# A change to a kernel

A Trainium2 kernel in Tile. Each change is traced through the code before it is run; then its result is given, and at the end why.

## The inputs

From the reference program:

~~~python
D_MODEL = 1024
BATCH = 1
SEQ = 256
DEPTH = 2
N_MIXERS = 2
N_POOL_LAYERS = (DEPTH + 1) // 2
N_ATTN_LAYERS = DEPTH // 2
ALPHA = (2.0 * DEPTH) ** 0.25
BETA = (8.0 * DEPTH) ** -0.25
LN_EPS = 1e-5
POOL_WINDOWS = (2, 4, 8, 16)
N_GROUPS = len(POOL_WINDOWS)
GROUP_W = D_MODEL // N_GROUPS
HEAD_DIM = 64
N_HEADS = D_MODEL // (2 * HEAD_DIM)
V_DIM = 2 * HEAD_DIM
D_ATTN = N_HEADS * V_DIM
Q_BLOCK = 128
NUM_BUCKETS = 32
MAX_EXACT = NUM_BUCKETS // 2
MAX_DISTANCE = 128
D_FF = ((int(math.ceil(8 * D_MODEL / 3)) + 255) // 256) * 256
DEPTH_2 = 1
N_HEADS_A = 8
N_HEADS_B = 8
D_A = N_HEADS_A * HEAD_DIM
D_B = N_HEADS_B * HEAD_DIM
N_IDX_HEADS = 8
IDX_DIM = 64
D_RNN = 512
N_RNN_BLOCKS = 8
RNN_BLOCK = D_RNN // N_RNN_BLOCKS
CONV_WIDTH = 4
LRU_C = 8.0
D_FF_2 = 4 * D_MODEL
MOBA_BLOCK = 256
MOBA_TOPK = 3
DSA_MAX_TOPK = 256
N_BUCKETS = 32
N_BRANCHES = 3
N_ATTN_HEADS = N_HEADS_A + N_HEADS_B
EPS = 1e-6
NEG = -1e30
D_IN = sum(IN_SPLITS)
_drawn_inputs = setup_inputs
def setup_inputs(seed=0):
    out = dict(first_inputs(seed))
    for name, value in second_inputs(seed + 1).items():
        if name != "x":
            out[name + "_2"] = value
    return out
def setup_inputs(seed=0):
    import zlib
    import numpy as np
    out = dict(_drawn_inputs(seed))
    spreads = {}
    factors = {'pool_scale': 4.373, 'subln_g': 5.042, 'b_r_2': 8.0, 'b_i_2': 6.576}
    for name, (base, spread) in spreads.items():
        noise = np.random.default_rng([zlib.crc32(name.encode()), seed]).standard_normal(out[name].shape)
        drawn = base * np.exp(spread * noise) if base else spread * noise
        out[name] = __import__('jax').numpy.asarray(drawn.astype(out[name].dtype))
    for name, factor in factors.items():
        out[name] = (out[name] * factor).astype(out[name].dtype)
    return out
~~~

## The kernel

This version passes the check below.

~~~python
import math
from contextlib import ExitStack
import numpy as np
import concourse.bass as bass
import concourse.tile as tile
from concourse import mybir
from concourse.masks import make_identity
from concourse._compat import with_exitstack
F32 = mybir.dt.float32
F32R = mybir.dt.float32r
AF = mybir.ActivationFunctionType
ALU = mybir.AluOpType
PSUM = bass.MemoryType.PSUM
P = 128
D = 1024
T = 256
KT = D // P
D_FF = 2816
D_FF_2 = 4096
ALPHA = 4.0 ** 0.25
LN_EPS = 1e-5
EPS = 1e-6
LAMBDA_INIT = 0.8 - 0.6 * math.exp(-0.3)
NEG = -1e30
MARK = -3e38
IDX_SCALE = (8 ** -0.5) * (64 ** -0.5)
GELU_C = math.sqrt(2.0 / math.pi)
WINDOWS = (2, 4, 8, 16)
NREL = 383
W_BUFS = 4
RAW_BUFS = 5
QA, KA, VA, QB, KB, VB, QI, KI, XC, YC, GT = 0, 512, 1024, 1536, 2048, 2560, 3072, 3584, 3656, 4168, 4680
MERGE = [(s[0], int(s[1])) for s in ("A0 A1 a0 a1 C0 C1 c0 c1 B0 B1 b0 A2 O0 b1 a2 C2 O1 c2 B2 b2 A3 a3 C3 c3 B3 b3 "
                                     "O2 O3").split()]
class Stream:
    def __init__(self, nc, pool, units, spare, spare_tile):
        self.nc, self.pool, self.units, self.spare, self.spare_tile = nc, pool, units, spare, spare_tile
        self.raw, self.w, self.pending, self.room = {}, {}, [], W_BUFS
        self.limit = 2 * len(units)
        self.aside = {}
        self.n_dma = self.n_high = self.n_low = self.n_used = 0
    def load(self, n=None):
        n = 2 * len(self.units) if n is None else n
        while self.n_dma < n:
            i = self.n_dma
            u, half = divmod(i, 2)
            n_k, f = self.units[u][1]
            if i not in self.aside:
                if sum(j not in self.aside for j in range(self.n_low, i)) == RAW_BUFS:
                    break
                self.raw[i] = [self.pool.tile([P, n_k // 2, f], F32, tag="raw", name=f"raw{i}", bufs=RAW_BUFS)]
                self.fetch(i)
            self.n_dma += 1
    def fetch(self, i):
        u, half = divmod(i, 2)
        srcs, (n_k, f) = self.units[u]
        n, k = f // len(srcs), half * (n_k // 2)
        for dst in self.raw[i]:
            for j, src in enumerate(srcs):
                self.nc.sync.dma_start(dst[:, :, j * n:(j + 1) * n], src[:, k:k + dst.shape[1]])
            k += dst.shape[1]
    def fetch_aside(self, i, pieces):
        self.aside[i] = self.raw[i] = pieces
        self.fetch(i)
    def high(self, force=False):
        i = self.n_high
        u, half = divmod(i, 2)
        if i >= self.n_dma or i >= self.limit and not force or not half and not self.room and u not in self.spare:
            return False
        n_k, f = self.units[u][1]
        if not half:
            self.w[u] = [], []
            if u in self.spare:
                self.tiles = [[self.spare_tile("bias", (n_k // 2, f)) for _ in range(2)],
                              [self.spare_tile("qk", (n_k // 4, f)) for _ in range(4)]]
            else:
                self.room -= 1
                self.tiles = [[self.pool.tile([P, n_k, f], F32R, tag=t, name=f"{t}{u}", bufs=W_BUFS)]
                              for t in ("wl", "wh")]
        lows, highs = ([t[:, k] for t in tiles for k in range(t.shape[1])] for tiles in self.tiles)
        r = slice(half * (n_k // 2), (half + 1) * (n_k // 2))
        self.w[u][0].extend(highs[r])
        self.w[u][1].extend(lows[r])
        if u in self.spare:
            hs, l = self.tiles[1][2 * half:2 * half + 2], self.tiles[0][half]
        else:
            hs, l = [self.tiles[1][0][:, r]], self.tiles[0][0][:, r]
        n = 0
        parts = []
        pieces = [raw[:, k:k + m] for raw in self.raw[i] for m in [min(raw.shape[1], hs[0].shape[1])]
                  for k in range(0, raw.shape[1], m)]
        if len(hs) < len(pieces):
            hs = [hs[0][:, k:k + 1] for k in range(n_k // 2)]
        for h, raw in zip(hs, pieces):
            self.nc.scalar.copy(h, raw)
            parts.append((l[:, n:n + h.shape[1]], raw, h.bitcast(F32)))
            n += h.shape[1]
        self.pending.append(parts)
        self.n_high += 1
        return True
    def low(self):
        for l, raw, h in self.pending.pop(0):
            self.nc.vector.tensor_sub(l, raw, h)
        del self.raw[self.n_low]
        self.n_low += 1
        self.load()
    def step(self):
        while self.n_low < self.n_high:
            self.low()
        two = self.room + self.n_high % 2 / 2 >= 1
        if self.high() and two:
            self.high()
    def need(self, u):
        while self.n_low < 2 * (u + 1):
            assert self.n_low < self.n_high or self.high(True), f"unit {u} has no room"
            self.low()
        return self.w[u]
    def take(self, n=1):
        self.n_used += n
        return list(range(self.n_used - n, self.n_used))
    def release(self, *us):
        self.room += sum(u not in self.spare for u in us)
class Side:
    def __init__(self, stream):
        self.active, self.stream = [], stream
    def add(self, gen, delay=0, after=(), first=False):
        self.active.insert(0 if first else len(self.active), [delay, gen, after])
        return gen
    def running(self, gens):
        return any(g in gens for _, g, _ in self.active)
    def tick(self, step=True):
        for e in list(self.active):
            if self.running(e[2]):
                continue
            if e[0]:
                e[0] -= 1
            elif next(e[1], self) is self:
                self.active.remove(e)
        if step:
            self.stream.step()
    def drain(self, *gens):
        while self.active if not gens else self.running(gens):
            self.tick()
@with_exitstack
def model_kernel(ctx: ExitStack, tc: tile.TileContext, a: dict, out: bass.AP, stop=None):
    nc = tc.nc
    sb = ctx.enter_context(tc.tile_pool(name="sb", bufs=1))
    ps = ctx.enter_context(tc.tile_pool(name="ps", bufs=1, space=PSUM))
    dr = ctx.enter_context(tc.tile_pool(name="dr", bufs=1, space=bass.MemoryType.DRAM))
    ctx.enter_context(tc.manual_schedule())
    uid = [0]
    BANKS = {"acc": 4, "mm": 2, "tr": 2}
    BUFS = {"rn": 8, "at": 6, "qk": 6, "gt": 4, "hh": 7, "hl": 7, "sm": 14, "bc": 4, "bias": 2}
    def nm(s):
        uid[0] += 1
        return f"{s}_{uid[0]}"
    def bank(tag):
        return ps.tile([P, 512], F32, tag=tag, name=nm(tag), bufs=BANKS[tag])
    def gen(tag="rn", shape=(512,), dt=F32):
        return sb.tile([P] + list(shape), dt, tag=tag, name=nm(tag), bufs=BUFS[tag])
    def small(n):
        return gen("sm", (n,))
    def flat(t_):
        return t_.rearrange("p a b -> p (a b)")
    def pair(b):
        return b.rearrange("p (j c) -> p j c", j=2)
    xs = [sb.tile([P, D], F32, name=f"x{t}") for t in range(2)]
    x2 = a["x"][0]
    band = [gen("qk", (2, 144)) for _ in range(2)], gen("qk", (4, P))
    load, load2 = nc.sync.dma_start, nc.scalar.dma_start
    for h in range(2):
        load2(band[0][h], a["c_band"][:, 2 * h:2 * h + 2, 0:144])
        load(xs[0][:, h * 512:(h + 1) * 512], x2[0:P, h * 512:(h + 1) * 512])
    def row(src, eng):
        t_ = gen("bc", (D,))
        eng.memset(t_, 0.0)
        load2(t_[0:P:32], bass.AP(src.tensor, src.offset, [[0, 4], [1, D]]))
        return t_
    pscale, ln_g = row(a["pool_scale"][0], nc.gpsimd), row(a["ln_mix_g"][0], nc.vector)
    def bcast(src, n=D):
        t_ = gen("bc", (n,))
        load(t_, bass.AP(src.tensor, src.offset, [[0, P], [1, n]]))
        return t_
    units = []
    def u_cols(w, c0, n=256):
        units.append(([w.rearrange("(k p) f -> p k f", p=P)[:, :, c0:c0 + n]], [w.shape[0] // P, n]))
    def u_wide(ws, c0):
        for h in range(2):
            units.append(([w.rearrange("(k p) f -> p k f", p=P)[:, 4 * h:4 * h + 4, c0:c0 + 512 // len(ws)] for w in ws],
                          [KT // 2, 512]))
    def u_rows(w, r0):
        units.append(([w[r0:r0 + 256].rearrange("(k p) f -> p k f", p=P)], [2, D]))
    spare = set()
    def u_spare(n):
        if n is not None:
            spare.add(len(units) + n)
    def u_ffn(mats, down, n_a):
        nch = down.shape[0] // 256
        for c in range(0, n_a, 2 // len(mats)):
            u_wide(mats, c * 256)
        for c in range(n_a, nch):
            for m in mats:
                u_cols(m, c * 256)
            if c == n_a:
                for j in range(n_a):
                    u_rows(down, j * 256)
            elif c > n_a:
                u_rows(down, (c - 1) * 256)
        u_rows(down, (nch - 1) * 256)
    u_ffn([a["w_gate"][0], a["w_up"][0]], a["w_down"][0], 2)
    u_spare(1)
    u_wide([a["w_qkv"][0]], 2048)
    u_cols(a["w_qkv"][0], 2048 + 512)
    for j in range(4):
        u_cols(a["w_qkv"][0], j * 256)
        u_cols(a["w_qkv"][0], 1024 + j * 256)
    u_cols(a["w_qkv"][0], 2048 + 768)
    for j in range(4):
        u_rows(a["w_o"][0], j * 256)
    u_spare(2)
    u_ffn([a["w_gate"][1], a["w_up"][1]], a["w_down"][1], 2)
    w_in = a["w_in_2"][0]
    u_spare(0)
    for c0 in (VA, VB):
        u_wide([w_in], c0)
    u_cols(w_in, KI, 72)
    for c0 in (QI, QI + 256, QA, KA, QA + 256, KA + 256, XC, XC + 256, YC, YC + 256, QB, KB, QB + 256, KB + 256):
        u_cols(w_in, c0)
    for what, j in MERGE:
        if what in "ABC":
            u_cols(w_in, GT + "ABC".index(what) * D + j * 256)
        elif what == "O":
            u_rows(a["w_o_2"][0], j * 256)
        else:
            u_cols(a[f"w_p{what}_2"][0], j * 256)
    u_spare(2)
    u_ffn([a["w_up_2"][0]], a["w_down_2"][0], 4)
    st = Stream(nc, sb, units, spare, lambda tag, shape: gen(tag, shape, F32R))
    pw = sb.tile([P, 8, 256], F32R, tag="wh", name="pw", bufs=W_BUFS).bitcast(F32)
    for h in range(2):
        load(pw[:, 4 * h:4 * h + 4], a["pool_w"][0, 2 * h:2 * h + 2].rearrange("g (k p) d -> p (g k) d", p=P))
    load(xs[1], x2[P:T])
    load(band[1], a["c_band"][:, :, 144:272])
    ln_gb = ln_g, bcast(a["ln_mix_b"][0])
    for i in (4, 5):
        st.fetch_aside(i, [gen("bias", (2, 512))])
    for i in (6, 7):
        st.fetch_aside(i, [gen("hl", (1, 512)) for _ in range(2)])
    w_whole = [w[:, k] for i in range(4, 8) for w in st.aside[i] for k in range(w.shape[1])]
    st.load()
    side = Side(st)
    ident = sb.tile([P, P], F32, name="ident")
    make_identity(nc, ident)
    for t_ in (pscale, ln_g):
        nc.vector.stream_shuffle(t_, t_, [0] * 32)
    mhalf = sb.tile([P, 1], F32, name="mhalf")
    nc.gpsimd.memset(mhalf, -0.5)
    one = sb.tile([P, 1], F32, name="one")
    nc.gpsimd.memset(one, 1.0)
    tiny = sb.tile([P, 1], F32, name="tiny")
    nc.gpsimd.memset(tiny, 1e-30)
    XTh = sb.tile([P, KT, T], F32R, name="XTh")
    XTl = sb.tile([P, KT, T], F32R, name="XTl")
    def split_from(src, h, l, scale=None):
        if scale is None:
            nc.scalar.copy(h, src)
            nc.vector.tensor_sub(l, src, h.bitcast(F32))
        else:
            nc.scalar.activation(h, src, AF.Copy if isinstance(scale, float) else AF.Identity, scale=scale)
            nc.vector.scalar_tensor_tensor(l, src, scale, h.bitcast(F32), op0=ALU.mult, op1=ALU.subtract)
    def mm3(o, lh, ll, rh, rl, first, last):
        nc.tensor.matmul(o, lhsT=lh, rhs=rh, start=first, stop=False)
        nc.tensor.matmul(o, lhsT=lh, rhs=rl, start=False, stop=False)
        nc.tensor.matmul(o, lhsT=ll, rhs=rh, start=False, stop=last)
    def proj_a(o, t, u, tick=True):
        wh, wl = st.need(u)
        s = slice(t * P, (t + 1) * P)
        for k in range(KT):
            mm3(o, XTh[:, k, s], XTl[:, k, s], wh[k], wl[k], k == 0, k == KT - 1)
        if t:
            st.release(u)
        if tick:
            side.tick()
    def proj_wide(o, t, u, h, middle=None):
        wh, wl = st.need(u)
        s = slice(t * P, (t + 1) * P)
        for k in range(KT // 2):
            if k == 2 and middle:
                middle()
            mm3(o, XTh[:, 4 * h + k, s], XTl[:, 4 * h + k, s], wh[k], wl[k], h == 0 and k == 0, h == 1 and k == 3)
        if t:
            st.release(u)
    def proj_b(u, xT=None, n=256):
        wh, wl = st.need(u)
        b = bank("mm")
        o = pair(b)
        nk = len(wh)
        for j in range((n + P - 1) // P):
            m = min(P, n - j * P)
            c = slice(j * P, j * P + m)
            for k in range(nk):
                x_h, x_l = (XTh[:, k], XTl[:, k]) if xT is None else (xT[k // 2][0][:, k % 2], xT[k // 2][1][:, k % 2])
                mm3(o[:m, j], wh[k][:, c], wl[k][:, c], x_h, x_l, k == 0, k == nk - 1)
            if xT is None and not j and n > P:
                side.tick()
        st.release(u)
        return b
    def down(acc, t, parts, first, last, halves=(0, 1), tick=True):
        s = slice(t * P, (t + 1) * P)
        for h in halves:
            c = slice(h * 512, (h + 1) * 512)
            for i, ((hh, hl), u) in enumerate(parts):
                wh, wl = st.need(u)
                for k in range(2):
                    mm3(acc[t][h], hh[:, k, s], hl[:, k, s], wh[k][:, c], wl[k][:, c],
                        first and i == 0 and k == 0, last and i == len(parts) - 1 and k == 1)
        if t and halves[-1]:
            st.release(*(u for _, u in parts))
        if tick:
            side.tick()
    def accs():
        return [[bank("acc") for _ in range(2)] for _ in range(2)]
    def hidden():
        return gen("hh", (2, 256), F32R), gen("hl", (2, 256), F32R)
    def rsqrt(v, eps=None):
        n = v.shape[-1]
        if eps is not None:
            r = small(n)
            nc.vector.tensor_scalar_add(r, v, eps)
            v = r
        r2 = small(n)
        nc.gpsimd.tensor_tensor(r2, v, mhalf.to_broadcast([P, n]) if n > 1 else mhalf, ALU.pow)
        return r2
    HALF = (slice(0, 512), slice(512, 1024))
    def x_transposed(src, t, h):
        b = bank("tr")
        for k in range(4):
            nc.tensor.transpose(b[:, k * P:(k + 1) * P], src[:, k * P:(k + 1) * P], ident)
        s = slice(t * P, (t + 1) * P)
        split_from(b.rearrange("p (k c) -> p k c", k=4), XTh[:, 4 * h:4 * h + 4, s], XTl[:, 4 * h:4 * h + 4, s])
    def square(x, acc_col, bias=0.0):
        nc.scalar.activation(gen(shape=(x.shape[-1],)), x, AF.Square, bias=bias, scale=1.0 / 32.0, accum_out=acc_col)
    def ln(t, acc, g, b, scale=None, between=(None,) * 4):
        x = xs[t]
        sums, var, nm, nm32 = small(2), small(2), small(1), small(1)
        between = [w or (lambda: None) for w in between]
        for h, c in enumerate(HALF):
            mix = acc[h]
            if scale is not None:
                mix = gen()
                nc.vector.tensor_mul(mix, acc[h], scale[:, c])
            nc.vector.scalar_tensor_tensor(x[:, c], x[:, c], ALPHA, mix, op0=ALU.mult, op1=ALU.add,
                                           accum_out=sums[:, h:h + 1])
        nc.vector.tensor_scalar(nm32, sums[:, 0:1], sums[:, 1:2], -1.0 / (32.0 * D), op0=ALU.add, op1=ALU.mult)
        nc.vector.tensor_scalar(nm, sums[:, 0:1], sums[:, 1:2], -1.0 / D, op0=ALU.add, op1=ALU.mult)
        for h, c in enumerate(HALF):
            square(x[:, c], var[:, h:h + 1], nm32)
        between[0]()
        y = [gen(), gen()]
        for h, c in enumerate(HALF):
            nc.vector.scalar_tensor_tensor(y[h], x[:, c], nm, g[:, c], op0=ALU.add, op1=ALU.mult)
            between[1 + h]()
        v = small(1)
        nc.vector.tensor_scalar(v, var[:, 0:1], var[:, 1:2], LN_EPS, op0=ALU.add, op1=ALU.add)
        rstd = rsqrt(v)
        between[3]()
        for h, c in enumerate(HALF):
            nc.vector.scalar_tensor_tensor(x[:, c], y[h], rstd, b[:, c], op0=ALU.mult, op1=ALU.add)
    def rms(t, squares, g):
        x, y, v = xs[t], [gen(), gen()], small(1)
        ss = [squares(h) for h in range(2)]
        nc.vector.tensor_scalar(v, ss[0], ss[1], EPS, op0=ALU.add, op1=ALU.add)
        rstd = rsqrt(v)
        for h, c in enumerate(HALF):
            nc.vector.scalar_tensor_tensor(y[h], x[:, c], rstd, g[:, c], op0=ALU.mult, op1=ALU.mult)
        return y
    def end_ln(t, acc, gb):
        ln(t, acc[t], *gb)
        yield
        for h, c in enumerate(HALF):
            x_transposed(xs[t][:, c], t, h)
    def end_ln_rms(t, acc, gb, g):
        def squares(h):
            square(xs[t][:, HALF[h]], ss[:, h:h + 1])
            return ss[:, h:h + 1]
        ss = small(2)
        ln(t, acc[t], *gb)
        y = rms(t, squares, g)
        yield
        for h in range(2):
            x_transposed(y[h], t, h)
    def end_rms(t, acc, g):
        def squares(h):
            x = xs[t][:, HALF[h]]
            nc.vector.tensor_add(x, x, acc[t][h])
            square(x, ss[:, h:h + 1])
            return ss[:, h:h + 1]
        ss = small(2)
        y = rms(t, squares, g)
        yield
        for h in range(2):
            x_transposed(y[h], t, h)
    def finish_out(acc, g, own, late):
        for t, parts in ((0, own), (1, late)):
            x, y = xs[t], gen("bc", (D,))
            ss = small(4)
            r = slice(t * P, (t + 1) * P)
            ends = [(0, 512), (512, D)] if not t else [(0, 512), (512, 768), (768, D)]
            for i, (c0, c1) in enumerate(ends):
                c = slice(c0, c1)
                if not t or not i:
                    down(acc, t, parts, False, True, (i,), False)
                    o = acc[t][i]
                else:
                    if i == 1:
                        down(acc, t, parts[:-1], False, True, (1,), False)
                        nc.vector.tensor_add(x[:, HALF[1]], x[:, HALF[1]], acc[t][1])
                        nc.vector.tensor_scalar_add(ss[:, 1:2], ss[:, 0:1], EPS)
                    (hh, hl), u = parts[-1]
                    wh, wl = st.need(u)
                    o = bank("mm")[:, 0:c1 - c0]
                    for k in range(2):
                        mm3(o, hh[:, k, r], hl[:, k, r], wh[k][:, c], wl[k][:, c], k == 0, k == 1)
                nc.vector.tensor_add(x[:, c], x[:, c], o)
                if not t or not i:
                    square(x[:, c], ss[:, i:i + 1])
                    if not i:
                        nc.vector.tensor_mul(y[:, c], x[:, c], g[:, c])
                    elif not t:
                        nc.vector.tensor_scalar(ss[:, 3:4], ss[:, 0:1], ss[:, 1:2], EPS, op0=ALU.add, op1=ALU.add)
                else:
                    nc.vector.tensor_tensor_reduce(gen(shape=(c1 - c0,)), x[:, c], x[:, c], scale=1.0 / D,
                                                   scalar=ss[:, i:i + 1], op0=ALU.mult, op1=ALU.add,
                                                   accum_out=ss[:, i + 1:i + 2])
            rstd = rsqrt(ss[:, 3:4])
            lo, hi = HALF
            nc.scalar.activation(y[:, lo], y[:, lo], AF.Copy, scale=rstd)
            nc.vector.scalar_tensor_tensor(y[:, hi], x[:, hi], rstd, g[:, hi], op0=ALU.mult, op1=ALU.mult)
            load(out[0][r, hi], y[:, hi])
            load2(out[0][r, lo], y[:, lo])
    def finish_layer(acc, end, own, late, n_next, quota):
        last = 2 * (st.n_used + n_next)
        st.limit = min(last, st.n_high + quota)
        down(acc, 0, own, False, True, tick=False)
        e0 = end(0, acc)
        next(e0)
        side.tick()
        for p in late[:-1]:
            down(acc, 1, [p], False, False, tick=False)
            side.tick()
        down(acc, 1, late[-1:], False, True, (0,), False)
        next(e0, None)
        st.limit = last
        down(acc, 1, late[-1:], False, True, (1,), False)
        e1 = end(1, acc)
        next(e1)
        side.tick()
        return e1
    def ffn(n_mats, nch, n_a, post_a, gate_b, post_b, end, pending, n_next=4, quota=0, n_late=3, aside={},
            whole=None):
        hT = {}
        us = [st.take(n_mats) for _ in range(n_a)]
        per_bank = 2 // n_mats
        for c in range(n_a):
            hT[c] = hidden()
        todo = []
        def transposed(mid, cs, t):
            tb = bank("tr")
            for i in range(2 * len(cs)):
                nc.tensor.transpose(tb[:, i * P:(i + 1) * P], mid[:, i * P:(i + 1) * P], ident)
            s = slice(t * P, (t + 1) * P)
            for i, c in enumerate(cs):
                split_from(tb[:, i * 256:(i + 1) * 256].rearrange("p (k c) -> p k c", k=2),
                           hT[c][0][:, :, s], hT[c][1][:, :, s])
        order = [(t, c0) for t in range(2) for c0 in range(0, n_a, per_bank)]
        if whole is not None:
            order.remove((0, 1))
            todo.append((post_a(whole), [1], 0))
        for t, c0 in order:
            b = bank("mm")
            mine = [us[c0 + i // n_mats][i % n_mats] for i in range(2)]
            last = not t and c0 + per_bank == n_a
            def next_tile():
                next(pending, None)
                st.limit = 2 * len(units)
            for i, u in enumerate(mine):
                proj_wide(b, t, u, i, next_tile if whole is not None and not t and i else None)
                if last and not i and whole is None:
                    next_tile()
                if i:
                    if todo:
                        transposed(*todo.pop())
                    mid = post_a(b)
                side.tick()
            todo.append((mid, range(c0, c0 + per_bank), t))
        acc = None
        late = []
        for c in range(n_a, nch):
            us_c = st.take(n_mats)
            b0 = proj_b(us_c[0])
            if todo:
                transposed(*todo.pop())
            mid = gate_b(b0)
            side.tick()
            if n_mats == 2:
                mid = post_b(mid, proj_b(us_c[1]))
                side.tick()
            hT[c] = hidden()
            split_from(mid, flat(hT[c][0]), flat(hT[c][1]))
            if acc is None:
                acc = accs()
            for d in (range(n_a) if c == n_a else [c - 1]):
                u = st.take()[0]
                down(acc, 0, [(hT[d], u)], d == 0, False)
                if d >= nch - n_late:
                    late.append((hT[d], u))
                else:
                    down(acc, 1, [(hT[d], u)], d == 0, False)
            if c in aside:
                aside[c]()
        late.append((hT[nch - 1], st.take()[0]))
        if end is None:
            return acc, late[-1:], late
        return finish_layer(acc, end, late[-1:], late, n_next, quota)
    def swiglu(n_a, end, pending, n_next, quota, aside, whole=None):
        def post_a(b):
            s, m = gen(shape=(256,)), gen(shape=(256,))
            nc.scalar.activation(s, b[:, 0:256], AF.Silu)
            nc.vector.tensor_mul(m, s, b[:, 256:512])
            return m
        def gate_b(b):
            s = gen()
            nc.scalar.activation(s, b, AF.Silu)
            return s
        def post_b(s, b):
            nc.vector.tensor_mul(s, s, b)
            return s
        return ffn(2, D_FF // 256, n_a, post_a, gate_b, post_b, end, pending, n_next, quota, aside=aside,
                   whole=whole)
    R0 = dr.tile([24, NREL], F32, name="R0")
    Rd = dr.tile([P, 24, NREL], F32, name="Rd")
    Rd_ap = Rd[:]
    nlam = sb.tile([P, 1], F32, name="nlam")
    sg = sb.tile([P, 1], F32, name="sg")
    tbl = gen("gt", (24,))[:33]
    oh = gen("gt", (NREL,))[:33]
    lamb = gen("gt", (256,))
    def load_small():
        load(tbl[0:32, 0:8], a["rel_table"])
        load(tbl[0:32, 8:24], a["rel_bias_2"])
        nc.gpsimd.memset(tbl[32:33, :], NEG)
        load(oh, a["c_onehot"])
        lp = a["lam_p"][0]
        load(lamb, bass.AP(lp.tensor, lp.offset, [[0, P], [1, 256]]))
        load(sg, a["subln_g"].rearrange("a v -> v a"))
    def position_bias():
        rb = bank("tr")
        nc.tensor.matmul(rb[:24, :NREL], lhsT=tbl, rhs=oh, start=True, stop=True)
        R = gen("gt", (NREL,))[:24]
        nc.vector.tensor_scalar_mul(R, rb[:24, :NREL], 8.0)
        load(R0, R)
        ld, le = small(2), small(2)
        for i in range(2):
            nc.vector.tensor_tensor_reduce(gen(shape=(64,)), lamb[:, 128 * i:128 * i + 64],
                                           lamb[:, 128 * i + 64:128 * i + 128],
                                           scale=1.0, scalar=0.0, op0=ALU.mult, op1=ALU.add, accum_out=ld[:, i:i + 1])
        nc.scalar.activation(le, ld, AF.Exp)
        nc.vector.tensor_sub(nlam, le[:, 1:2], le[:, 0:1])
        nc.vector.tensor_scalar_add(nlam, nlam, -LAMBDA_INIT)
        nc.vector.tensor_scalar_mul(sg, sg, 1.0 - LAMBDA_INIT)
    def spread_bias(h0):
        load(Rd[:, h0:h0 + 4], R0[h0:h0 + 4][None, :, :].to_broadcast([P, 4, NREL]))
    def load_bias(h0):
        bt = gen("bias", (4, T))
        load(bt, bass.AP(Rd_ap.tensor, Rd_ap.offset + h0 * NREL + 127, [[24 * NREL - 1, P], [NREL, 4], [1, T]]))
        return bt
    rnn_rows = []
    rnn = sb.tile([P, 8, 4], F32, name="rnn")
    cw, par = rnn[:, 0:4], rnn[:, 4:8]
    sp8 = sb.tile([P, 3, 4], F32, name="sp8")
    def load_rnn():
        rows = gen("gt", (P,))[0:32]
        rnn_rows.append(rows)
        load(rows[0:16], a["conv_w_2"][0].rearrange("i (c p) -> (i c) p", p=P))
        for i, n_ in enumerate(("conv_b_2", "b_r_2", "b_i_2", "lru_lambda_2")):
            load(rows[16 + 4 * i:20 + 4 * i], a[n_][0].rearrange("(c p) -> c p", p=P))
    def rnn_params():
        tb = bank("tr")
        nc.tensor.transpose(tb[:, 0:32], rnn_rows[0], ident[:32, :32])
        nc.vector.tensor_copy(rnn.rearrange("p a b -> p (a b)"), tb[:, 0:32])
        yield
        lam = par[:, 3]
        nl, ab, e, z, z2, ser = (small(4) for _ in range(6))
        nc.vector.tensor_scalar_mul(nl, lam, -1.0)
        nc.vector.tensor_tensor(ab, lam, nl, ALU.min)
        nc.scalar.activation(e, ab, AF.Exp)
        yield
        nc.vector.tensor_scalar_add(z, e, 2.0)
        nc.vector.reciprocal(z, z)
        nc.vector.tensor_mul(z, z, e)
        nc.vector.tensor_mul(z2, z, z)
        nc.vector.tensor_scalar(ser, z2, 1.0 / 17.0, 1.0 / 15.0, op0=ALU.mult, op1=ALU.add)
        for d in (13, 11, 9, 7, 5, 3, 1):
            nc.vector.tensor_mul(ser, ser, z2)
            nc.vector.tensor_scalar_add(ser, ser, 1.0 / d)
            yield
        nc.vector.tensor_mul(ser, ser, z)
        nc.vector.tensor_scalar(nl, nl, 0.0, None, op0=ALU.max)
        nc.vector.scalar_tensor_tensor(sp8[:, 0], ser, 2.0, nl, op0=ALU.mult, op1=ALU.add)
        nc.vector.tensor_scalar_mul(sp8[:, 1], sp8[:, 0], -8.0)
        nc.vector.tensor_scalar_mul(sp8[:, 2], sp8[:, 0], -16.0)
        nc.vector.tensor_scalar_mul(sp8[:, 0], sp8[:, 0], 8.0)
    def pool_diff(t, i):
        b = bank("tr" if (i + t) % 2 == 0 else "mm")
        n = 144 - 16 * t
        for j in range(3 * i, min(3 * i + 3, KT)):
            g = j // 2
            nc.tensor.matmul(b[:, j % 3 * n:(j % 3 + 1) * n], lhsT=xs[t][:, j * P:(j + 1) * P],
                             rhs=band[1][:, g] if t else band[0][g // 2][:, g % 2], start=True, stop=True)
        return b
    def from_psum(b, t, i):
        n, m = 144 - 16 * t, min(3, KT - 3 * i)
        o, b = (x_[:, 0:n * m].rearrange("p (j c) -> p j c", j=m) for x_ in (gen(), b))
        nc.scalar.copy(o[:, :, 16 * t:], b[:, :, 16 * t:])
        return o
    def add_tail(i):
        b = b1[i][:, 0:P * d1[i].shape[1]].rearrange("p (j c) -> p j c", c=P)
        nc.vector.tensor_add(d1[i][:, :, 0:16], b[:, :, 0:16], d0[i][:, :, P:144])
    def pool_product(d, h):
        b = bank("acc")
        for w in range(4 * h, 4 * h + 4):
            nc.tensor.matmul(b[:, w % 4 // 2 * 256:(w % 4 // 2 + 1) * 256], lhsT=d[w // 3][:, w % 3, 0:P], rhs=pw[:, w],
                             start=w % 2 == 0, stop=w % 2 == 1)
        return b
    d0 = [from_psum(pool_diff(0, i), 0, i) for i in range(3)]
    pb = [pool_product(d0, h) for h in range(2)]
    b1 = [pool_diff(1, i) for i in range(3)]
    d1 = [from_psum(b1[i], 1, i) for i in range(3)]
    ln(0, pb, *ln_gb, pscale, (lambda: add_tail(0), lambda: (add_tail(1), add_tail(2)), None, None))
    pb = [pool_product(d1, h) for h in range(2)]
    st.limit = 4
    x0 = []
    for h, c in enumerate(HALF):
        b = bank("tr")
        for k in range(4):
            nc.tensor.transpose(b[:, k * P:(k + 1) * P], xs[0][:, 512 * h + k * P:512 * h + (k + 1) * P], ident)
        x0.append((b.rearrange("p (k c) -> p k c", k=4), slice(4 * h, 4 * h + 4), gen("gt")))
        nc.scalar.copy(x0[h][2], b)
    whole = bank("mm")
    for k in range(KT):
        nc.tensor.matmul(whole, lhsT=x0[k // 4][2][:, k % 4 * P:(k % 4 + 1) * P], rhs=w_whole[k],
                         start=k == 0, stop=k == KT - 1)
    for b, ks, _ in x0:
        nc.scalar.copy(XTh[:, ks, 0:P], b)
    def x0_low(h):
        b, ks, _ = x0[h]
        nc.vector.tensor_sub(XTl[:, ks, 0:P], b, XTh[:, ks, 0:P].bitcast(F32))
    st.high()
    def after_stats():
        x0_low(0)
        st.low()
        st.high()
        x0_low(1)
        st.low()
    ln(1, pb, *ln_gb, pscale, (st.high, None, lambda: (st.low(), st.high()), after_stats))
    def end_pool():
        for h, c in enumerate(HALF):
            x_transposed(xs[1][:, c], 1, h)
        yield
    pending = end_pool()
    def dump():
        next(pending, None)
        for t in range(2):
            nc.sync.dma_start(out[0][t * P:(t + 1) * P], xs[t])
    if stop == "pool":
        return dump()
    gb1 = []
    def load_ln(g, b):
        gb1.append((bcast(g), bcast(b)))
    pending = swiglu(2, lambda t, acc: end_ln(t, acc, gb1[-1]), pending, 3, 2, {
        2: load_small, 3: lambda: load_ln(a["ln_ffn_g"][0], a["ln_ffn_b"][0]), 4: position_bias,
        5: lambda: spread_bias(0), 6: lambda: spread_bias(4), 7: load_rnn}, whole)
    if stop == "ffn0":
        return dump()
    def v_proj(v, n, pending):
        us = st.take(n)
        for t in range(2):
            for j0 in range(0, n, 2):
                b = bank("mm")
                js = range(j0, min(j0 + 2, n))
                for j in js:
                    if len(js) == 2:
                        proj_wide(b, t, us[j], j - j0)
                    else:
                        proj_a(b[:, 0:256], t, us[j], False)
                    if j == js[-1]:
                        nc.scalar.copy(v[t][:, j0 * 256:js[-1] * 256 + 256], b[:, 0:256 * len(js)])
                    if not t and j == 2:
                        next(pending, None)
                        st.limit = 2 * len(units)
                    side.tick()
    def v_last(v):
        u = st.take()[0]
        b = bank("mm")
        for t in range(2):
            proj_a(b[:, t * 256:(t + 1) * 256], t, u, False)
            if t:
                for i in range(2):
                    nc.scalar.copy(v[i][:, 768:1024], b[:, i * 256:(i + 1) * 256])
            side.tick()
    def proj_t():
        u = st.take()[0]
        b = proj_b(u)
        o = gen("qk", (2, 256))
        nc.scalar.copy(flat(o), b)
        side.tick()
        return o
    SPAN = (slice(0, P), slice(P, 3 * P))
    def softmax(qT, kT, j, bias_of, out):
        bs = [bank("acc") for _ in range(2)]
        for t in range(2):
            for c in range(2):
                r = slice(c * 64, (c + 1) * 64)
                nc.tensor.matmul(bs[c][:, SPAN[t]], lhsT=qT[r, j, t * P:(t + 1) * P], rhs=kT[r, j, 0:P * (t + 1)],
                                 start=True, stop=True)
        nmx, sm = small(4), small(4)
        s = [gen("at", (384,)), gen("at", (384,))]
        for t in range(2):
            for c in range(2):
                i = 2 * t + c
                nc.vector.tensor_tensor_reduce(s[c][:, SPAN[t]], bs[c][:, SPAN[t]], bias_of(c, t), scale=-0.125,
                                               scalar=3e38, op0=ALU.add, op1=ALU.min, accum_out=nmx[:, i:i + 1])
        yield
        for t in range(2):
            for c in range(2):
                i = 2 * t + c
                nc.scalar.activation(s[c][:, SPAN[t]], s[c][:, SPAN[t]], AF.Exp, bias=nmx[:, i:i + 1], scale=-1.0,
                                     accum_out=sm[:, i:i + 1])
        out.extend((s, sm))
        yield
    def transpose3(src):
        tb = bank("tr")
        for k in range(3):
            nc.tensor.transpose(tb[:, k * P:(k + 1) * P], src[:, k * P:(k + 1) * P], ident)
        o = gen("at", (384,))
        nc.scalar.copy(o, tb[:, 0:384])
        return o
    def diff_head(qT, kT, j, head, hT, v, bias):
        sx = []
        yield from softmax(qT, kT, j, lambda c, t: bias[head // 4][:, head % 4, P - t * P:T], sx)
        (p0, p1), sm = sx
        rc, nr = small(4), small(2)
        nc.vector.reciprocal(rc, sm)
        nc.vector.tensor_scalar_mul(nr, rc.rearrange("p (t c) -> p c t", c=2)[:, 1], nlam)
        for t in range(2):
            nc.vector.tensor_scalar_mul(p0[:, SPAN[t]], p0[:, SPAN[t]], rc[:, 2 * t:2 * t + 1])
            nc.vector.scalar_tensor_tensor(p0[:, SPAN[t]], p1[:, SPAN[t]], nr[:, t:t + 1], p0[:, SPAN[t]],
                                           op0=ALU.mult, op1=ALU.add)
        yield
        aT = transpose3(p0)
        yield
        ob = bank("acc")
        vc = slice(head * P, (head + 1) * P)
        nc.tensor.matmul(ob[:, 0:P], lhsT=aT[:, 0:P], rhs=v[0][:, vc], start=True, stop=True)
        nc.tensor.matmul(ob[:, P:2 * P], lhsT=aT[:, P:2 * P], rhs=v[0][:, vc], start=True, stop=False)
        nc.tensor.matmul(ob[:, P:2 * P], lhsT=aT[:, 2 * P:3 * P], rhs=v[1][:, vc], start=False, stop=True)
        ss, ms = small(2), small(2)
        o = gen("at", (256,))
        for t in range(2):
            nc.scalar.activation(o[:, t * P:(t + 1) * P], ob[:, t * P:(t + 1) * P], AF.Square, accum_out=ss[:, t:t + 1])
        yield
        nc.gpsimd.tensor_scalar(ms, ss, 1.0 / 128.0, LN_EPS, op0=ALU.mult, op1=ALU.add)
        rstd = rsqrt(ms)
        yield
        for t in range(2):
            c = slice(t * P, (t + 1) * P)
            nc.vector.tensor_scalar_mul(o[:, c], ob[:, c], rstd[:, t:t + 1])
        yield
        tb = bank("tr")
        for t in range(2):
            c = slice(t * P, (t + 1) * P)
            nc.tensor.transpose(tb[:, c], o[:, c], ident)
        split_from(tb[:, 0:256], hT[0][:, j], hT[1][:, j], sg)
    v = [gen("bc", (D,)) for _ in range(2)]
    v_proj(v, 3, pending)
    side.add(rnn_params())
    bias = [load_bias(0), load_bias(4)]
    hts = []
    heads = []
    for j in range(4):
        qT, kT = proj_t(), proj_t()
        hts.append(hidden())
        for i in range(2):
            g = diff_head(qT, kT, i, 2 * j + i, hts[j], v, bias)
            if j == 3 and not i:
                next(g)
            heads.append(side.add(g, 2 * i if j < 3 else i))
    v_last(v)
    gb = bcast(a["ln_mix_g"][1]), bcast(a["ln_mix_b"][1])
    parts = list(zip(hts, st.take(4)))
    acc = [[bank("mm"), bank("mm")], None]
    for t, j in ((0, 0), (0, 1), (1, 0), (1, 1), (0, 2)):
        side.drain(*heads[2 * j:2 * j + 2])
        if t and not acc[1]:
            acc[1] = [bank("acc"), bank("acc")]
        for halves in ((0,), (1,)) if j or t else ((0, 1),):
            down(acc, t, parts[j:j + 1], j == 0, False, halves)
    side.drain()
    pending = finish_layer(acc, lambda t, acc: end_ln(t, acc, gb), parts[3:], parts[2:], 4, 2)
    if stop == "attn":
        return dump()
    rg = []
    pending = swiglu(2, lambda t, acc: end_ln_rms(t, acc, gb1[-1], rg[0]), pending, 4, 2, {
        3: lambda: load_ln(a["ln_ffn_g"][1], a["ln_ffn_b"][1]),
        4: lambda: rg.append(bcast(a["norm_mix_g_2"][0])), 5: lambda: spread_bias(8), 6: lambda: spread_bias(12),
        7: lambda: spread_bias(16), 8: lambda: spread_bias(20)})
    if stop == "ffn1":
        return dump()
    v = [gen("bc", (D,)) for _ in range(2)]
    v_proj(v, 4, pending)
    bias_a = [load_bias(8), load_bias(12)]
    wri = gen("bc", (2, 4, P))
    nc.gpsimd.memset(wri, 0.0)
    for i, n_ in enumerate(("w_r_2", "w_i_2")):
        w = a[n_][0].rearrange("(c two) p d -> two p c d", two=2)
        for q in range(2):
            load(wri[q * 64:(q + 1) * 64, i, :, q * 64:(q + 1) * 64], w[q])
    u = st.take()[0]
    kb_ = proj_b(u, n=72)
    kwT = gen("at", (T,))
    kiT = gen("at", (T,))
    nc.scalar.copy(kwT[:72], kb_[:72, 0:T])
    nc.scalar.copy(kiT[0:64], kb_[:64, 0:T])
    load(kiT[64:128], kwT[0:64])
    qiT = [proj_t(), proj_t()]
    wi = sb.tile([P, 2, 8], F32, name="wi")
    wks = [sb.tile([P, P * (t + 1)], F32, name=f"wk{t}") for t in range(2)]
    def indexer():
        tb = bank("tr")
        for t in range(2):
            nc.tensor.transpose(tb[:, t * P:t * P + 72], kwT[:72, t * P:(t + 1) * P], ident[:72, :72])
        for t in range(2):
            nc.vector.tensor_copy(wi[:, t], tb[:, t * P + 64:t * P + 72])
        yield
        for t in range(2):
            nk = P * (t + 1)
            sc = gen("at", (T,))[:, 0:nk]
            for hp in range(4):
                sv = [bank("acc")[:, 0:nk] for _ in range(2)]
                rl = [gen("at", (T,))[:, 0:nk] for _ in range(2)]
                qv = qiT[hp // 2]
                for c in range(2):
                    r = slice(c * 64, (c + 1) * 64)
                    nc.tensor.matmul(sv[c], lhsT=qv[r, hp % 2, t * P:(t + 1) * P], rhs=kiT[r, 0:nk],
                                     start=True, stop=True)
                for c in range(2):
                    nc.scalar.activation(rl[c], sv[c], AF.Relu)
                    w = wi[:, t, 2 * hp + c:2 * hp + c + 1]
                    if hp == 0 and c == 0:
                        nc.vector.tensor_scalar_mul(sc, rl[c], w)
                    else:
                        nc.vector.scalar_tensor_tensor(sc, rl[c], w, sc, op0=ALU.mult, op1=ALU.add)
                if hp % 2:
                    yield
            nc.vector.tensor_scalar_mul(sc, sc, IDX_SCALE)
            nc.gpsimd.affine_select(wks[t], sc, pattern=[[-1, nk]], compare_op=ALU.is_ge, fill=NEG, base=t * P,
                                    channel_multiplier=1)
    bias0 = []
    bias_b = {}
    def select_keys():
        for t in range(2):
            wk = wks[t]
            for r in range(8):
                m8 = small(8)
                nc.vector.max(m8, wk)
                nc.vector.match_replace(wk, m8, wk, MARK)
                if t or r % 2:
                    yield
            nc.vector.tensor_scalar(wk, wk, MARK, 8.0 * NEG, op0=ALU.not_equal, op1=ALU.mult)
    def mask_bias(j):
        bias_b[j] = load_bias(16 + 4 * j)
        if not j:
            bias0.append(gen("bc", (8, P)))
        yield
        yield
        nc.vector.tensor_tensor(bias0[0][:, 4 * j:4 * j + 4], bias_b[j][:, :, P:T],
                                wks[0][:, None, :].to_broadcast([P, 4, P]), ALU.add)
        yield
        nc.vector.tensor_tensor(bias_b[j], bias_b[j], wks[1][:, None, :].to_broadcast([P, 4, T]), ALU.add)
    ycT = [hidden(), hidden()]
    def recurrent(xr, y):
        xc, r, u, (tt0, a0) = ([gen(shape=(2, T)) for _ in range(2)] for _ in range(4))
        for j in range(2):
            for i in range(2):
                c = 2 * j + i
                nc.scalar.activation(xc[j][:, i], xr[j][:, i], AF.Identity, bias=par[:, 0, c:c + 1],
                                     scale=cw[:, 3, c:c + 1])
            yield
        for j in range(2):
            for i in range(2):
                c = 2 * j + i
                for w in range(1, 4):
                    nc.vector.scalar_tensor_tensor(xc[j][:, i, w:], xr[j][:, i, :T - w], cw[:, 3 - w, c:c + 1],
                                                   xc[j][:, i, w:], op0=ALU.mult, op1=ALU.add)
                yield
        yield
        for j in range(2):
            for gi, dst in enumerate((r[j], u[j])):
                b = bank("tr")
                for i in range(2):
                    c = 2 * j + i
                    nc.tensor.matmul(b[:, i * T:(i + 1) * T], lhsT=wri[:, gi, c], rhs=xc[j][:, i], start=True,
                                     stop=True)
                for i in range(2):
                    c = 2 * j + i
                    nc.scalar.activation(dst[:, i], b[:, i * T:(i + 1) * T], AF.Sigmoid, bias=par[:, 1 + gi, c:c + 1])
                yield
        for j in range(2):
            nc.vector.tensor_mul(u[j], u[j], xc[j])
        av = [a0, r[0]]
        th, e2 = [tt0, xc[0]], xc
        for j in range(2):
            for i in range(2):
                c = 2 * j + i
                z = r[j][:, i]
                nc.scalar.activation(e2[j][:, i], z, AF.Exp, scale=sp8[:, 2, c:c + 1])
                nc.scalar.activation(th[j][:, i], z, AF.Tanh, scale=sp8[:, 0, c:c + 1])
                nc.scalar.activation(av[j][:, i], z, AF.Exp, scale=sp8[:, 1, c:c + 1])
                yield
            nc.vector.scalar_tensor_tensor(th[j], e2[j], 1.0, th[j], op0=ALU.add, op1=ALU.mult)
        y2 = [xc[1], r[1]]
        for j in range(2):
            nc.scalar.activation(y2[j], y[j], AF.Square)
            nc.scalar.activation(y2[j], y2[j], AF.Identity, scale=0.044715, bias=one)
        yield
        for j in range(2):
            nc.vector.tensor_mul(y2[j], y2[j], y[j])
        for j in range(2):
            nc.scalar.activation(th[j], th[j], AF.Sqrt, bias=tiny)
        yield
        for j in range(2):
            nc.vector.tensor_mul(u[j], u[j], th[j])
            nc.scalar.activation(y2[j], y2[j], AF.Tanh, scale=GELU_C)
        for j in range(2):
            for i in range(2):
                nc.vector.tensor_tensor_scan(th[j][:, i], av[j][:, i], u[j][:, i], 0.0, ALU.mult, ALU.add)
        yield
        for j in range(2):
            nc.vector.scalar_tensor_tensor(y[j], y2[j], 1.0, y[j], op0=ALU.add, op1=ALU.mult)
            nc.vector.tensor_mul(y[j], y[j], th[j])
        yield
        for j in range(2):
            nc.scalar.activation(ycT[j][0], y[j], AF.Copy, scale=0.5)
        yield
        for j in range(2):
            nc.vector.scalar_tensor_tensor(ycT[j][1], y[j], 0.5, ycT[j][0].bitcast(F32), op0=ALU.mult, op1=ALU.subtract)
    def head_pair(qT, kT, j, pr, b0, b1, v0, yT):
        sx = []
        yield from softmax(qT, kT, j, lambda c, t: (b0, b1)[t](2 * pr + c), sx)
        p, sm = sx
        rc = small(4)
        nc.vector.reciprocal(rc, sm)
        for t in range(2):
            for c in range(2):
                nc.vector.tensor_scalar_mul(p[c][:, SPAN[t]], p[c][:, SPAN[t]], rc[:, 2 * t + c:2 * t + c + 1])
        yield
        pT = [transpose3(p[c]) for c in range(2)]
        yield
        ob = bank("acc")
        for k in range(2):
            for c in range(2):
                r = slice(c * 64, (c + 1) * 64)
                vc = slice(v0 + (2 * pr + c) * 64, v0 + (2 * pr + c + 1) * 64)
                q = slice(k * P, T)
                nc.tensor.matmul(ob[r, q], lhsT=v[k][:, vc], rhs=pT[c][:, (0, T)[k]:(T, 384)[k]],
                                 start=k == 0, stop=k == 1, skip_group_check=True)
        h, l = yT[0][:, pr % 2], yT[1][:, pr % 2]
        nc.scalar.copy(h, ob[:, 0:T])
        yield
        nc.vector.tensor_sub(l, ob[:, 0:T], h.bitcast(F32))
    yaT = [hidden(), hidden()]
    ybT = []
    ind = side.add(indexer())
    ma, d = [], []
    def heads_of(pairs, j, qT, kT, b0, b1, v0, yT, after=()):
        for i in range(2):
            g = head_pair(qT, kT, i, 2 * j + i, b0, b1, v0, yT)
            pairs.append(side.add(g, 2 if j else 4 * i, pairs[i:i + 1] if j else after, True))
    def moba(j):
        heads_of(ma, j, proj_t(), proj_t(), lambda h: bias_a[j][:, h % 4, P:T], lambda h: bias_a[j][:, h % 4], 0, yaT[j])
    def dsa(j, after):
        heads_of(d, j, proj_t(), proj_t(), lambda h: bias0[0][:, h], lambda h: bias_b[j][:, h % 4], 512, ybT[j], after)
    moba(0)
    sel = side.add(select_keys(), after=[ind])
    moba(1)
    xr = proj_t(), proj_t()
    y = []
    rec = side.add(recurrent(xr, y))
    for _ in range(2):
        y.append(proj_t())
    masks = [side.add(mask_bias(j), after=[sel] + ma[2 * j:2 * j + 2], first=True) for j in range(2)]
    ybT.extend((hidden(), hidden()))
    dsa(0, masks[:1])
    dsa(1, ())
    rg2 = []
    acc = None
    gates, merged, late = {}, {}, []
    branch_T = {"a": (yaT, ma), "b": (ybT, d), "c": (ycT, [rec])}
    for what, j in MERGE:
        u = st.take()[0]
        if what in "ABC":
            b = proj_b(u)
            g = gates[what, j] = gen("gt")
            nc.scalar.activation(g, b, AF.Tanh, scale=0.5)
            side.tick()
        elif what == "O":
            if acc is None:
                acc = accs()
            if j < 3:
                down(acc, 0, [(merged[j], u)], j == 0, False, tick=False)
                side.tick(j < 2)
            if j < 2:
                down(acc, 1, [(merged[j], u)], j == 0, False)
            else:
                late.append((merged[j], u))
        else:
            yT, done = branch_T[what]
            side.drain(*done)
            b = proj_b(u, yT)
            g = gates.pop((what.upper(), j))
            nc.vector.scalar_tensor_tensor(g, g, 1.0, b, op0=ALU.add, op1=ALU.mult)
            if what == "a":
                merged[j] = g
            else:
                nc.vector.tensor_add(merged[j], merged[j], g)
            if what == "b":
                mj, merged[j] = merged[j], hidden()
                split_from(mj, flat(merged[j][0]), flat(merged[j][1]), 0.5)
            side.tick()
            if what == "b" and not j:
                rg2.append(bcast(a["norm_mlp_g_2"][0]))
    pending = finish_layer(acc, lambda t, acc: end_rms(t, acc, rg2[0]), late[-1:], late, 4, 0)
    if stop == "mix":
        return dump()
    rg3 = []
    def post(b):
        s = gen()
        nc.scalar.activation(s, b, AF.Relu)
        nc.vector.tensor_mul(s, s, b)
        return s
    acc, own, late = ffn(1, D_FF_2 // 256, 4, post, post, None, None, pending,
                         aside={5: lambda: rg3.append(bcast(a["final_norm_g_2"]))})
    finish_out(acc, rg3[0], own, late)
_INS = ['x', 'pool_w', 'pool_scale', 'w_qkv', 'w_o', 'lam_p', 'subln_g', 'rel_table', 'w_gate', 'w_up', 'w_down',
        'ln_mix_g', 'ln_mix_b', 'ln_ffn_g', 'ln_ffn_b', 'rel_bias_2', 'norm_mix_g_2', 'w_in_2', 'conv_w_2',
        'conv_b_2', 'w_r_2', 'b_r_2', 'w_i_2', 'b_i_2', 'lru_lambda_2', 'w_pa_2', 'w_pb_2', 'w_pc_2', 'w_o_2',
        'norm_mlp_g_2', 'w_up_2', 'w_down_2', 'final_norm_g_2']
def _constants():
    band = np.zeros((P, 4, 272), np.float32)
    tt = np.arange(T)
    for g, win in enumerate(WINDOWS):
        cnt = np.minimum(tt + 1, win)
        src, dst = tt[:, None], tt[None, :]
        m = ((src <= dst) & (src > dst - win)) / cnt[None, :] - np.eye(T)
        band[:, g, 0:144] = m[0:P, 0:144]
        band[:, g, 144:272] = m[P:T, P:T]
    onehot = np.zeros((33, NREL), np.float32)
    for j in range(NREL):
        n = 255 - j
        if n < 0:
            b = 32
        elif n < 16:
            b = n
        else:
            b = min(31, 16 + int(np.float32(np.log(np.float32(n / 16.0))) / np.float32(math.log(8.0)) * 16))
        onehot[b, j] = 1.0
    return {"c_band": band, "c_onehot": onehot}
def build(inputs, stop=None):
    import concourse.bacc as _bacc
    nc = _bacc.Bacc("TRN2", target_bir_lowering=False, num_devices=1)
    arrays, args = {}, {}
    for name, v in [(n, inputs[n]) for n in _INS] + list(_constants().items()):
        v = np.ascontiguousarray(v)
        arrays[f"in_{name}_dram"] = v
        args[name] = nc.dram_tensor(f"in_{name}_dram", v.shape, mybir.dt.from_np(v.dtype), kind="ExternalInput").ap()
    out = nc.dram_tensor("out_0_dram", (1, T, D), F32, kind="ExternalOutput").ap()
    with tile.TileContext(nc) as tc:
        model_kernel(tc, args, out, stop)
    return nc, arrays
def kernel(**inputs):
    from concourse.bass_utils import run_bass_kernel_spmd as _run
    nc, arrays = build(inputs)
    r = _run(nc, [arrays], core_ids=[0])
    return r.results[0]["out_0_dram"]
~~~

## The check

Each version is built for the chip and then run in the instruction-level simulator with its race detector on. The run must end, and the outputs must be finite and agree with the reference within bounds. A version can fail by a data race, a semaphore race, a deadlock, NaN or inf, wrong values, a read of memory that it has not written, or a refusal by the build. The simulator fills memory that was never written with NaN and refuses most reads of bytes that still belong to an earlier tile. Tile gives a tile its slot at its first write; tiles of one tag take their slots in the order in which the code first writes them, while other ready work may be reordered; a deadlock over slots is found when the kernel is built. The race detector takes semaphore waits and drains, with what follows from them, as order. Queue order serves between TensorE's matmuls and transposes, except in the row-tile case below; on another engine it does not order a compute instruction's write after an earlier compute instruction's read, whatever the distance. It also counts as data races, when nothing orders them, two engines on one PSUM bank and 32-partition quadrant, reads included; two matmuls from different row tiles of one tiling mode into one bank and quadrant; and two Pool instructions in which different Q7 cores both read or both write the same 16 partitions, the cores being counted from each operand's start partition. A wait on an engine's compute instruction covers its earlier compute instructions. Most reads of SBUF or PSUM bytes last written under another tensor's name are refused, padding included.

## Change 1, to the kernel above

~~~diff
--- before.py
+++ after.py
@@ -173,7 +173,6 @@
         load(xs[0][:, h * 512:(h + 1) * 512], x2[0:P, h * 512:(h + 1) * 512])
     def row(src, eng):
         t_ = gen("bc", (D,))
-        eng.memset(t_, 0.0)
         load2(t_[0:P:32], bass.AP(src.tensor, src.offset, [[0, 4], [1, D]]))
         return t_
     pscale, ln_g = row(a["pool_scale"][0], nc.gpsimd), row(a["ln_mix_g"][0], nc.vector)
~~~

### Trace

1. The diff has one hunk. In `row`, the line `eng.memset(t_, 0.0)` is removed. It touches two tiles of tag "bc" (shape [128, 1024] F32, 4 slots): `pscale`, memset on Pool, and `ln_g`, memset on Vector. The argument `eng` becomes unused. The DMA `load2(t_[0:P:32], ...)` stays and becomes the first write of each tile.

2. What the DMA writes. `t_[0:P:32]` names partitions 0, 32, 64 and 96. The source is `[[0, 4], [1, D]]`, that is, the same 1024-float row four times. Four partitions per tile receive the row; the other 124 partitions of each tile receive nothing from it.

3. Who else writes these tiles before their first read? `pscale` and `ln_g` are next named in
`for t_ in (pscale, ln_g): nc.vector.stream_shuffle(t_, t_, [0] * 32)`.
Between `row` and that loop stand loads of `pw`, `xs[1]`, `band[1]`, `bcast(a["ln_mix_b"][0])`, the aside fetches, `st.load()` and `make_identity`. None names these two tiles. `ln_gb = ln_g, bcast(...)` only makes a tuple. So before the shuffle partitions 1–31, 33–63, 65–95 and 97–127 are unwritten under these names.

4. What does the shuffle read? Its input operand is the whole tile `t_`, 128 partitions by 1024 floats. The mask `[0] * 32` makes every output partition of a 32-partition quadrant take that quadrant's partition 0. In values, then, only partitions 0, 32, 64 and 96 matter, and each of those holds the row. The final data in `pscale` and `ln_g` would be the right broadcast with or without the zeros.

5. Does that make the read harmless? The operand's access pattern still covers all 128 partitions: the engine streams every lane in and the permutation comes afterwards. The skill's Vector engine page places the reshape block, with its 32-way SHUFFLE, ahead of the crossbar and behind the read ports, so lanes 1–31 are fetched. A check on input bytes sees 124 partitions never written. The memset in the passing version has no other use in the values, since the shuffle overwrites all partitions; its presence fits the purpose of making those bytes written before the read.

6. What would those bytes be? The "bc" tag has 4 slots, and `pscale` and `ln_g` are the first two tiles of that tag, so no earlier "bc" tile's data is in them. They are never-written memory, filled with NaN. How such a read shows is the question: as an uninitialised read at the shuffle, or as NaN downstream. If the simulator merely moved bytes, the NaN lanes would be discarded by the mask and nothing would spread: each output lane gets the finite value of its quadrant's lane 0. So NaN in an output is unlikely. If it checks operands for bytes never written, the message concerns a read of unwritten memory.

7. Ordering without the memset. Formerly the DMA waited for the memset on Pool or Vector; now the DMA starts with no predecessor on the tile. The shuffle still depends on the DMA through the tile's partitions 0, 32, 64, 96, so a wait on it is generated. The in-place shuffle reads and writes one operand in one instruction, as before. The later reads `scale[:, c]` and `g[:, c]` in `ln` follow it on Vector with tracked dependencies. No new race appears.

8. Slots. A tile takes its slot at its first write; the first writes are now the two `load2` calls, still in the code order `pscale`, `ln_g`, then the `bcast` for `ln_mix_b`. Three of 4 "bc" slots are used at that point, as before. No wait on a slot is added, so no deadlock. Removing a Pool instruction and a Vector instruction takes away no increment that a handwritten wait counts, because the code has no handwritten waits.

9. Build rules. The strided four-partition DMA destination steps partitions in dim 0 and is unchanged. The shuffle's operands are unchanged. Whether the builder itself refuses a tile read before it is fully written is not shown in the printed lines; nothing else in the hunk offers the build a reason to refuse.

10. Weighing. The one fault is certain on every schedule: `stream_shuffle(t_, t_, [0] * 32)` takes in 124 partitions per tile that nobody has written. Values would survive it through the mask, which leaves some chance of a pass if only the selected lanes are looked at, and a smaller one of a NaN finding. The expected first failure is the read of never-written memory at the shuffle of `pscale`.

Verdict before the run: it reads memory that it has not written, or goes out of bounds (chance of passing: 10 in 100).

### Result

The version read memory that it had not written, or went out of bounds.

~~~text
RuntimeError: Attempt to read data for sbuf tensor bc_4_74 (id: 11) accessed memory that's partially uninitialized
~~~

## Trying a fix

Steps 5 and 10 found this fault. `bc_4_74` is `pscale`, whose `nm` counter gives 4 after three "qk" tiles; `ln_g` has the same gap. A repair can write all 128 partitions without the memset: a full broadcast by `load2` does, making the shuffle needless.

~~~diff
--- before.py
+++ after.py
@@ -174,5 +174,5 @@
     def row(src, eng):
         t_ = gen("bc", (D,))
-        load2(t_[0:P:32], bass.AP(src.tensor, src.offset, [[0, 4], [1, D]]))
+        load2(t_, bass.AP(src.tensor, src.offset, [[0, P], [1, D]]))
         return t_
     pscale, ln_g = row(a["pool_scale"][0], nc.gpsimd), row(a["ln_mix_g"][0], nc.vector)
@@ -251,6 +251,4 @@
     ident = sb.tile([P, P], F32, name="ident")
     make_identity(nc, ident)
-    for t_ in (pscale, ln_g):
-        nc.vector.stream_shuffle(t_, t_, [0] * 32)
     mhalf = sb.tile([P, 1], F32, name="mhalf")
     nc.gpsimd.memset(mhalf, -0.5)
~~~

Each `load2` now writes the row to every partition, with the same source pattern that `bcast` uses for `ln_mix_b`. The readers in `ln` therefore depend on the DMA directly and get the values that the shuffle used to make. First writes keep their order and the "bc" count stays three of four. The new risk is small: more bytes on the scalar queue and a direct wait from Vector on each DMA. Chance of passing: 95 in 100.

The patched version passed the check.

The run confirms that a full broadcast by `load2` with no shuffle passes; the patched version was not run on a chip. It cures the fault, since every byte is written before it is read, and the memset stays out. It gives up the four-partition load: each DMA now writes 128 partitions, and `eng` stays unused. Both hunks ran together, so neither is proven alone. The wait from Vector on each DMA, which the try lists as a new risk, is not new: the shuffle ran on Vector and waited on the same DMAs.

## Why change 1 failed

The rule comes from the check: for most reads, every byte of an operand has to be written before it is read, whether or not the result depends on it. In the passing kernel, `eng.memset(t_, 0.0)` supplied those writes before the shuffle.

The zeros did not reach the result, because the mask selects only lanes that hold the row. On a chip the stale lanes would likely be read and dropped, in which case only the checker objects; this was not run there.

The trace in hindsight. The forecast was right. Steps 3 to 5 decided it, and they hold. Step 6 left open whether the simulator would merely move the bytes or check the operand; the message settles that it checks, and at `pscale`, as step 10 expected. Step 9 left open a refusal by the build; a simulator read error shows that the build went through. Step 5 leans on the reshape block's place in the pipeline, which supports the reading but was not needed: the operand's access pattern alone decides.

To carry over. When a memset ahead of a partial-partition DMA is removed, compare the bytes that the remaining writes fill before each read with that read's whole operand; a shuffle mask that discards the other lanes does not excuse them in this simulator.
